# A change to a kernel

A Trainium2 kernel in raw Bass. Each change is traced through the code before it is run; then its result is given, and at the end why.

## The inputs

From the reference program:

~~~python
D_MODEL = 1024
BATCH = 1
SEQ = 1024
DEPTH = 1
DEC_BATCH = 8
DEC_SEQ = 8
PAST_LEN = 2048
PAGE_SIZE = 128
HEAD_DIM = 64
A_WIDTH = D_MODEL // 2
N_HEADS_A = A_WIDTH // HEAD_DIM
IDX_HEADS = 4
IDX_DIM = 64
IDX_SCALE = (IDX_HEADS * IDX_DIM) ** -0.5
ATT_SCALE = HEAD_DIM ** -0.5
TOPK_MAX = 256
Q_BLOCK = 128
REL_BUCKETS = 32
REL_MAX_DIST = 128
HEAD_B = 64
B_WIDTH = D_MODEL // 2
N_HEADS_B = B_WIDTH // HEAD_B
D_DECAY = 64
D_AAA = 64
D_GATE = 128
GN_EPS = 64e-5
D_FF = 4 * D_MODEL
RMS_EPS = 1e-6
RWKV_SPLIT = (B_WIDTH, D_DECAY, B_WIDTH, B_WIDTH, D_AAA, D_GATE)
RWKV_COLS = 3 * B_WIDTH + D_DECAY + D_AAA + D_GATE
RWKV_OFF = 3 * A_WIDTH + IDX_HEADS * IDX_DIM + IDX_DIM + IDX_HEADS
SPLIT_SIZES = (A_WIDTH, A_WIDTH, A_WIDTH, IDX_HEADS * IDX_DIM, IDX_DIM, IDX_HEADS, RWKV_COLS, D_MODEL, D_MODEL)
N_COLS = RWKV_OFF + RWKV_COLS + 2 * D_MODEL
kernel_name = 'hybrid_dsa_rwkv7_gated_step'
~~~

The reference program's inputs, by name, type and shape:

~~~text
x_prompt: float32 [1, 1024, 1024]
x_sample: float32 [8, 8, 1024]
cache_k: float32 [160, 128, 8, 64]
cache_v: float32 [160, 128, 8, 64]
cache_idx_k: float32 [160, 128, 64]
state_wkv: float32 [8, 8, 64, 64]
state_shift: float32 [8, 1024]
page_table: int32 [8, 16]
rel_bias: float32 [32, 8]
norm_mix: float32 [1024]
w_in: float32 [1024, 5700]
rwkv_mu: float32 [1792]
rwkv_w0: float32 [512]
rwkv_w2: float32 [64, 512]
rwkv_a0: float32 [512]
rwkv_a2: float32 [64, 512]
rwkv_g2: float32 [128, 512]
rwkv_k_k: float32 [512]
rwkv_k_a: float32 [512]
rwkv_r_k: float32 [8, 64]
rwkv_ln_w: float32 [512]
rwkv_ln_b: float32 [512]
w_branch_a: float32 [512, 1024]
w_branch_b: float32 [512, 1024]
w_out: float32 [1024, 1024]
norm_mlp: float32 [1024]
w_mlp_in: float32 [1024, 4096]
w_mlp_out: float32 [4096, 1024]
norm_final: float32 [1024]
~~~

## The kernel

This version passes the check below. Parts that the changes do not touch are left out, as marked.

~~~python
import itertools
from contextlib import ExitStack
import concourse.bass as bass
import numpy as np
from concourse import mybir
F32 = mybir.dt.float32
BF16 = mybir.dt.bfloat16
I32 = mybir.dt.int32
ALU = mybir.AluOpType
ACT = mybir.ActivationFunctionType
AX = mybir.AxisListType
ds = bass.ds
D = 1024
# ... lines 14 to 25 left out
FF = 4 * D
# ... lines 27 to 34 left out
class Prog:
# ... lines 36 to 46 left out
    def ps(self, name, shape, stack):
        return stack.enter_context(self.nc.psum_tensor(self._name(name), shape, F32))
    def sem(self, name):
        self.sems.append(self.counts.enter_context(self.nc.semaphore(self._name(name))))
        return self.sems[-1]
# ... lines 52 to 70 left out
class Chain:
    def __init__(self, eng, sem):
        self.eng, self.sem, self.n, self.seen = eng, sem, 0, 0
# ... lines 74 to 83 left out
    def restart(self):
        assert self.seen == self.n, "wait before the loop, and at the end of its body"
# ... lines 86 to 116 left out
SEARCHED = [i for i in range(NI) if (i + 1) * 128 > TOPK]
S_OFF = {i: sum((j + 1) * 128 for j in SEARCHED if j < i) for i in SEARCHED}
# ... lines 119 to 121 left out
def load_and_norm(nc, p, x_prompt, x_sample, state_shift, gain, w_in):
    own = ExitStack()
    RING = 4
# ... lines 125 to 131 left out
    const_made, neg_made, g_in, eps_set, squared, rooted, chain, scaled, h_turned, h_kept, x_turned, x_kept = (p.sem("ln_" + n) for n in (
# ... lines 133 to 137 left out
    with own, nc.Block() as block:
        @block.sync
        def _(sp):
            for n in range(NI):
                if n >= RING:
                    sp.wait_ge(scaled, n - RING + 1)
                    sp.wait_ge(x_turned, n - RING + 1)
# ... lines 145 to 149 left out
            sp.wait_ge(x_turned, NI - RING + 1)
# ... lines 151 to 166 left out
        def _(pe):
# ... lines 168 to 175 left out
            def turn_x(n):
# ... lines 177 to 183 left out
                ins.then_inc(x_turned, 1)
# ... lines 185 to 189 left out
        def _(act):
# ... lines 191 to 196 left out
            def keep_x(n):
                act.wait_ge(x_turned, n + 1)
# ... lines 199 to 247 left out
    rows = [p.shared[:, 4096 + n * NT:4096 + n * NT + NT] for n in range(3)]
# ... lines 249 to 252 left out
DIRECT, ROUNDS = 9, 30
# ... lines 254 to 264 left out
def project_score_select(nc, p, w_in, rel_bias, one_hot, idxk_prompt, idxk_sample, cache_idx_k, page_table, shift_prompt,
# ... lines 266 to 269 left out
    SLOTS, RING = W_SLOTS, 4
# ... lines 271 to 321 left out
    PAIRS, STEP, SELECT, ROUND, FINISH = 3 * CHUNK * NBK + 0.3, 1.84, 94.0, 8.0, 7.0
# ... lines 323 to 329 left out
        if step in BY_ACT2:
# ... lines 331 to 334 left out
    def target(u, step, c):
        rows = (low, gd) if u % 2 == 0 else (stage[:, 0, :], stage[:, 1, :])
        lower = step in ("P5", "P7", "P4")
        at = (2 if step in ("P6", "P3", "P5", "P7") else 0) + c
# ... lines 339 to 347 left out
    with own, nc.Block() as block:
        @block.sync
        def _(sp):
# ... lines 351 to 434 left out
            def pair_rows():
                for u, pair in enumerate(pairs[0:NPR - 1]):
# ... lines 437 to 440 left out
                    for n in range(2):
                        sp.dma_start(p.proj[pair[n][2]], rows[n][:, :]).then_inc(u_out[u % 2], 16)
# ... lines 443 to 459 left out
        def _(pool):
# ... lines 461 to 465 left out
            for n, x in enumerate((low, gd)):
                pool.wait_ge(S["kept"], 3 * (4 + n))
# ... lines 468 to 479 left out
        def _(pe):
            MM = nc.tensor.matmul
            def project():
                loads = [0] * SLOTS
                for n, (parts, width, _) in enumerate(blocks):
                    loads[n % SLOTS] += len(parts)
                    wk = w[:, n % SLOTS, :].rearrange("p (k c) -> p k c", k=KO)
                    for c, (t0, m) in enumerate(CHX):
                        q = 3 * n + c
                        for half in range(2):
# ... lines 490 to 492 left out
                            if half == 0 and q >= 2:
                                pe.wait_ge(S["kept"], q - 1)
# ... lines 495 to 513 left out
            def turn_kw():
                for g in range(3):
                    yield 17.0 + 1.2 * g
                    if g == 0:
                        pe.wait_ge(S["kept"], 3)
# ... lines 519 to 525 left out
            def dots_new():
                for u, (i, h, c, n) in enumerate(units):
                    yield NEW + ITEM * u
                    if u == 0:
                        pe.wait_ge(S["ki_in"], 32)
                        pe.wait_ge(S["kept"], 9)
# ... lines 532 to 580 left out
            def project_pairs():
# ... lines 582 to 584 left out
                for u in range(NPR):
# ... lines 586 to 589 left out
                    for step in STEPS:
                        for c in range(2):
                            yield unit_key(u, step, c)
                            if step == "P1" and c == 0:
# ... lines 594 to 596 left out
                                if u == 1:
                                    pe.wait_ge(S["kept"], 3 * NBK)
# ... lines 599 to 613 left out
        def _(act):
            def keep():
                for n, (_, width, blk) in enumerate(blocks):
                    m_ = n - 5
                    for c, (t0, m) in enumerate(CHX):
# ... lines 619 to 631 left out
                        nc.scalar.copy(dst[:, t0:t0 + m], B[0:width, 6 + q % 2, 0:m]).then_inc(S["kept"], 1)
                    if n in (3, 4):
                        continue
                    act.wait_ge(S["kept"], 3 * n + 3)
# ... lines 636 to 672 left out
            def keep_pairs():
                for u in range(NPR):
                    for step in BY_ACT2:
                        for c in range(2):
# ... lines 677 to 686 left out
                            nc.scalar.copy(target(u, step, c), product(u, step, c)).then_inc(S["u_act"], 1)
# ... lines 688 to 702 left out
        def _(dve):
# ... lines 704 to 724 left out
            for u, (i, h, c, n) in enumerate(units):
# ... lines 726 to 735 left out
                if h == IH - 1 and i < NI and c + n == (i + 1) * 128:
                    j, whole = SEARCHED.index(i), p.sc[:, S_OFF[i]:S_OFF[i] + (i + 1) * 128]
# ... lines 738 to 793 left out
            def finish():
                at = SELECT + ROUND * ROUNDS
                yield at
                for i in range(NI):
                    if i not in SEARCHED:
                        if i:
                            ch.mark(V.memset(p.mask[:, M_OFF[i]:M_OFF[i] + i * 128], 0.0))
                        ch.mark(V.tensor_copy(p.mask[:, M_OFF[i] + i * 128:M_OFF[i + 1]], p.neg_p[:, :]))
                for q, (j, m, x) in enumerate(tiles[-1:] + tiles[:-1]):
                    n = x.shape[1]
                    k = at + 1.0 + FINISH * q
                    a, t, r, c = above[0:m, 0:n], ties[0:m, 0:n], rank[0:m, 0:n], cnt[0:m, j:j + 1]
                    yield k
                    ch.done(V.tensor_scalar(a, x, p.hi[0:m, j:j + 1], 0.0, ALU.is_gt, ALU.add, accum_out=c))
                    yield k + 0.16 * FINISH
                    ch.mark(V.scalar_tensor_tensor(out=t, in0=x, scalar=p.lo[0:m, j:j + 1], in1=a,
                                                   op0=ALU.is_gt, op1=ALU.subtract))
                    ch.done(V.tensor_scalar(c, c, -1.0, float(TOPK), ALU.mult, ALU.add))
                    yield k + 0.32 * FINISH
                    ch.done(V.tensor_tensor_scan(r, t, zeros[0:m, 0:1].to_broadcast([m, n]), 0.0, ALU.add, ALU.add))
                    yield k + 0.6 * FINISH
                    ch.done(V.scalar_tensor_tensor(out=r, in0=r, scalar=c, in1=t, op0=ALU.is_le, op1=ALU.mult))
                    yield k + 0.74 * FINISH
                    ch.done(V.tensor_tensor(a, a, r, ALU.add))
                    yield k + 0.88 * FINISH
                    i = SEARCHED[j] if j < nj - 1 else None
                    out = msk[:, :] if i is None else p.mask[:, M_OFF[i]:M_OFF[i + 1]]
                    ins = V.tensor_scalar(out, a, 1.0, -NEG, ALU.subtract, ALU.mult)
                    if i is None:
                        ins.then_inc(S["s_mask"], 1)
                        dve.wait_ge(S["s_mask"], 1)
                    else:
                        ch.done(ins)
            def add_pairs():
                for u in range(NPR):
                    for step in BY_DVE2:
                        for c in range(2):
# ... lines 831 to 833 left out
                            to = target(u, step, c)
                            V.tensor_tensor(to, to, product(u, step, c), ALU.add).then_inc(S["u_dve"], 1)
# ... lines 836 to 850 left out
            def weight_sums():
                for u in range(NPR):
                    a11, a12, a21, a22, s1, s2, s4 = sides(u)
                    yield PAIRS - 5.0 if u == 0 else PAIRS + 9.1 if u == 1 else unit_key(u - 1, "P2", 0) + 0.02
                    dve.wait_ge(u_in[u % 2], 32 * (u // 2) + 32)
                    if u >= 2:
                        dve.wait_ge(S["u_made"], 14 * (u - 1))
                    ch.done(V.tensor_tensor(s1, a21, a22, ALU.add))
                    ch.mark(V.tensor_tensor(s2, s1, a11, ALU.subtract))
                    ch.done(V.tensor_tensor(a21, a11, a21, ALU.subtract))
                    V.tensor_tensor(s4, a12, s2, ALU.subtract).then_inc(S["u_summed"], 1)
# ... lines 862 to 868 left out
def rwkv_constants():
# ... lines 870 to 891 left out
    at, cols = {}, 0
    for n, a in parts.items():
        at[n] = (cols, cols + a.shape[1])
        cols += a.shape[1]
    return np.ascontiguousarray(np.concatenate(list(parts.values()), 1)), at
def weave(*streams):
    ahead = [[next(s), n, s] for n, s in enumerate(streams)]
    while ahead:
        first = min(ahead)
        try:
            first[0] = next(first[2])
        except StopIteration:
            ahead.remove(first)
def rwkv(nc, p, a, wkv_prompt, wkv_sample, const_d):
# ... lines 906 to 909 left out
    _, at = rwkv_constants()
# ... lines 911 to 935 left out
    rows = sb("k_b_v_rows", [128, 4, 3, 128])
# ... lines 937 to 959 left out
    AB, IB, SA = (2, 4, 2, 4), (7, 5), (3, 5)
# ... lines 961 to 972 left out
    before = [16 * sum(len(parts) for parts, _, _ in projection_blocks(w_in)[0:DIRECT][n::W_SLOTS]) for n in range(W_SLOTS)]
# ... lines 974 to 1020 left out
    with own, nc.Block() as block:
# ... lines 1022 to 1097 left out
        def _(pe):
# ... lines 1099 to 1204 left out
            def hop(i, L, s):
# ... lines 1206 to 1208 left out
                elif s == 1:
                    pe.wait_ge(S["h_kept"], i * 4 + L + 1)
                    pe.wait_ge(S["x_turned"], i * 4 + L + 1)
# ... lines 1212 to 1223 left out
            def level_x(i, L, l):
                pe.wait_ge(S["p_kept"], i * 2 * LV + 2 * l + L + 1)
                if l == 0:
                    pe.wait_ge(S["x_turned"], i * 4 + 2 + L + 1)
# ... lines 1228 to 1479 left out
        def _(act):
# ... lines 1481 to 1506 left out
            def shifted(x_, to, mu):
                xs_, ts_ = (y_[:, TP:NT].rearrange("p (b t) -> p b t", b=NB) for y_ in (x_, to))
                nc.scalar.mul(to[:, 1:TP], x_[:, 0:TP - 1], mu).then_inc(S["shifted"], 1)
# ... lines 1510 to 1686 left out
        def _(dve):
# ... lines 1688 to 1789 left out
            def turn_hop(i, L, s):
                dve.wait_ge(S["h_kept"], i * 4 + s + L + 1)
                V.transpose(xt[:, L, :, :].rearrange("p n c -> p (n c)"), x[:, L, :, :].rearrange("p n c -> p (n c)"))\
                    .then_inc(S["x_turned"], 1)
# ... lines 1794 to 1806 left out
            def keep_ends(i, g):
                f, ar = fs[i % 2], ars[i % 2]
                dve.wait_ge(S["e_made"], i * 4 + g + 1)
                cs, to = slice(4 * g, 4 * g + 4), slice(4 * (g % 2), 4 * (g % 2) + 4)
# ... lines 1811 to 1836 left out
            def sample(i, step):
# ... lines 1838 to 1843 left out
                both = slice(SA[0], SA[1] + 1, 2)
# ... lines 1845 to 1984 left out
def attention(nc, p, k_prompt, v_prompt, k_sample, v_sample, cache_k, cache_v, page_table):
# ... lines 1986 to 2016 left out
    R = p.ps("turned_or_scored_ps", [128, 4, 512], own)
# ... lines 2018 to 2041 left out
        cut = sorted({0, f, n} | {c for c, _ in P_CHUNKS[t]})
        return [(a, b, a >= f) for a, b in zip(cut, cut[1:])]
    with own, nc.Block() as block:
# ... lines 2045 to 2112 left out
        def _(pool):
# ... lines 2114 to 2121 left out
            for u in range(2 * NI * HP):
                i, t, h = u // (2 * NI), (u // 2) % NI, u % 2
                if u >= 3:
                    pool.wait_ge(S["kept"], u - 2)
# ... lines 2126 to 2129 left out
        def _(pe):
# ... lines 2131 to 2153 left out
            def turn_probs(G, h, g):
                i, t = divmod(G, NI)
                pe.wait_ge(S["exped"], 2 * G + h + 1)
                to = take_turn(i, ("p", t, h, g))
# ... lines 2158 to 2176 left out
            def prompt():
                for i in range(HP):
                    for m, (name, rows) in enumerate((("v", v), ("k", k))):
                        for g in range(3):
# ... lines 2181 to 2183 left out
                            to = take_turn(i, (name, g))
# ... lines 2185 to 2209 left out
            def turn_keys(b, j, c):
                J = b * NQ + j
# ... lines 2212 to 2215 left out
                to = take(("keys", J, c), S["kt_act" if c % 2 else "kt_dve"], 2 * J + c // 2 + 1)
# ... lines 2217 to 2220 left out
            def scores(b, j):
                J = b * NQ + j
# ... lines 2223 to 2226 left out
                to = take(("scores", b, j), S["masked"], J + 1)
# ... lines 2228 to 2230 left out
            def scores_new(b):
                if b == 0:
                    pe.wait_ge(S["new_k"], 16)
                to = take(("new", b), S["masked_new"], b + 1)
# ... lines 2235 to 2237 left out
            def turn_sample_probs(b, q_):
                pe.wait_ge(S["s_exped"], b + 1)
                to = take(("probs", b, q_), *((S["p_act"], 2 * b + q_ // 2 + 1) if q_ % 2 else
# ... lines 2241 to 2269 left out
            def new_values():
                yield 0.62
                pe.wait_ge(S["new_v"], 16)
                to = take("values", S["vn_made"], 1)
# ... lines 2274 to 2302 left out
        def _(act):
# ... lines 2304 to 2326 left out
            def exp(u):
# ... lines 2328 to 2330 left out
                act.wait_ge(S["kept"], u + 1)
# ... lines 2332 to 2356 left out
            def keep_keys():
                for J in range(NB * NQ):
                    b, j = divmod(J, NQ)
                    for c in (1, 3):
# ... lines 2361 to 2364 left out
                        nc.scalar.copy(ktb[:, J % 2, c, :], R[:, bank["keys", J, c], :]).then_inc(S["kt_act"], 1)
            def probs():
# ... lines 2367 to 2369 left out
                nc.scalar.copy(vn[0:TS, :], R[0:TS, bank["values"], :]).then_inc(S["vn_made"], 1)
                for b in range(NB):
# ... lines 2372 to 2375 left out
                    for q_ in (1, 3):
# ... lines 2377 to 2380 left out
                        nc.scalar.copy(pr[:, q_ * QP:q_ * QP + QP, :].rearrange("p g c -> p (g c)"),
                                       R[:, bank["probs", b, q_], :]).then_inc(S["p_act"], 1)
# ... lines 2383 to 2390 left out
        def _(dve):
# ... lines 2392 to 2401 left out
            def keep_chunk(G, n, h):
# ... lines 2403 to 2432 left out
                V.tensor_scalar(ng[:, s:s + 1], mx[:, h, 0:1], last, -1.0, ALU.max, ALU.mult).then_inc(S["kept"], 1)
# ... lines 2434 to 2465 left out
            def keep_keys():
                for J in range(NB * NQ):
                    b, j = divmod(J, NQ)
                    for c in (0, 2):
# ... lines 2470 to 2473 left out
                        V.tensor_copy(ktb[:, J % 2, c, :], R[:, bank["keys", J, c], :]).then_inc(S["kt_dve"], 1)
            def mask(b, j):
                J = b * NQ + j
# ... lines 2477 to 2531 left out
                    V.tensor_scalar(ar[:, :], OS, ris[:, s:s + 1], None, ALU.mult).then_inc(S["rows"], 1)
# ... lines 2533 to 2540 left out
class Halves:
# ... lines 2542 to 2547 left out
    def __init__(self, nc, p, own, tag, kinds, kts, slots, on_pool, ps):
        self.nc, self.p, self.kinds, self.kts, self.slots, self.on_pool, self.ps = nc, p, kinds, kts, slots, on_pool, ps
# ... lines 2550 to 2590 left out
    def multiply(self, pe, u, right, before=None, emptied=None, behind_first=None):
        a11, a12, s3, a22, s1, s2, s4 = self.sides(u)
        left = {"P1": a11, "P2": a12, "P3": s4, "P4": a22, "P5": s1, "P6": s2, "P7": s3}
        free = {"P1": (u - 1, "P4"), "P2": (u - 1, "P2"), "P5": (u - 1, "P3"), "P6": (u, "P1"), "P3": (u, "P5"),
                "P7": (u, "P6"), "P4": (u, "P7")}
        kt = self.kts[u]
        pe.wait_ge(*self.loaded(u))
        for step in self.STEPS:
            if step == "P5":
                pe.wait_ge(*self.weights_summed(u))
            for c in range(2):
# ... lines 2602 to 2604 left out
                elif n >= 0:
                    pe.wait_ge(*self.nth_kept(n, last, c))
                for k in range(kt):
                    if before and c == 0:
                        before(step, k)
                    ins = self.nc.tensor.matmul(self.ps[:, 2 * self.BANK[step] + c, 0:272], left[step][:, k, :],
# ... lines 2611 to 2616 left out
    def out(self, eng, u, step, c):
        eng.wait_ge(self.made, self.nth_made(u, step, c))
        return self.ps[:, 2 * self.BANK[step] + c, 0:272]
    @staticmethod
    def target(step, rows, c):
        a = 272 * c
        top, low = rows
        return {"P1": top[:, a:a + 272], "P2": top[:, a:a + 272], "P6": top[:, 544 + a:816 + a],
                "P3": top[:, 544 + a:816 + a], "P5": low[:, 544 + a:816 + a], "P7": low[:, 544 + a:816 + a],
                "P4": low[:, a:a + 272]}[step]
    def keep_by_act(self, act, u, rows, steps=BY_ACT):
        for step in steps:
            for c in range(2):
                self.nc.scalar.copy(self.target(step, rows, c), self.out(act, u, step, c)).then_inc(self.by_act, 1)
    def add_by_dve(self, dve, u, step, rows):
        for c in range(2):
            ps = self.out(dve, u, step, c)
            if step in self.BEFORE:
                dve.wait_ge(*self.nth_kept(u, self.BEFORE[step], c))
            to = self.target(step, rows, c)
            self.nc.vector.tensor_tensor(to, to, ps, ALU.add).then_inc(self.by_dve, 1)
class Quarters:
    ORDER = ("P1", "P6", "P7", "P4", "P5", "P2", "P3")
    STEPS = ("P1", "P2", "P5", "P6", "P3", "P7", "P4")
    RAW = ("P1", "P2", "P3")
    OPENS = ("P1", "P2", "P5")
    BEFORE = {"P2": "P1", "P3": "P6", "P7": "P5"}
    AFTER = {"P1": "P2", "P6": "P3", "P5": "P7"}
    SEQ = [(0, "P1"), (0, "P2"), (0, "P5")]
    for q in range(7):
        SEQ += [(q, "P6")] + [(q + 1, "P1")] * (q < 6) + [(q, "P3"), (q, "P7")]
        SEQ += [(q + 1, "P2"), (q + 1, "P5")] * (q < 6) + [(q, "P4")]
# ... lines 2649 to 2655 stand in the diff
    def nth(self, q, step):
        return self.SEQ.index((q, step))
    def product(self, r, q, step):
        return self.made, len(self.SEQ) * r + self.nth(q, step) + 1
    def kept(self, r, q, step):
        if (q, step) in self.ACTS:
            return self.by_act, len(self.ACTS) * r + self.ACTS.index((q, step)) + 1
        return self.by_dve, len(self.DVES) * r + self.DVES.index((q, step)) + 1
    def banks(self, q, step):
        if step == "P2":
            return 2, 3
        if step in ("P5", "P3"):
            return 4, 5
        return (0, 1) if q % 2 else (6, 7)
    def pair(self, ps, q, step):
        a, b = self.banks(q, step)
        return ps[:, a:b + 1, 0:272]
# ... lines 2673 to 2682 left out
    def part(base, step):
        k, t = {"P1": (0, 0), "P2": (0, 0), "P6": (0, 1), "P3": (0, 1), "P5": (1, 1), "P7": (1, 1), "P4": (1, 0)}[step]
        return base[:, 2 * k:2 * k + 2, 272 * t:272 * t + 272]
def right_sides(b, t1, t2, t4, kt):
    b11, b21 = b[:, 0:kt, 0:544], b[:, kt:2 * kt, 0:544]
    t3, b22 = b[:, 0:kt, 544:1088], b[:, kt:2 * kt, 544:1088]
    return {"P1": b11, "P2": b21, "P3": b22, "P4": t4, "P5": t1, "P6": t2, "P7": t3}
def merge_and_mlp(nc, p, x1, w_a, w_b, w_out, gain, w_1, w_2):
    own = ExitStack()
    H2, R, LO, HI = KO // 2, FF // D, slice(0, 544), slice(544, 1088)
    A, BR, OUT, ML = 0, H2, 2 * H2, 3 * H2
    N = ML + R * H2
    ps = p.ps("ps_mm", [128, 8, 512], own)
    d = Halves(nc, p, own, "mm", ["keep"] * (2 * H2) + ["add"] * (H2 + H2 * R), [HP // 2] * (2 * H2) + [H2] * (H2 + R * H2),
               [u % 3 for u in range(ML)] + [2, 1, 0, 2] * R, list(range(BR + 1, OUT)), ps)
# ... lines 2698 to 2711 left out
    flat = hm.rearrange("p k t -> p (k t)")
    quarter = {n: flat[:, 2048 * i:2048 * i + 2048].rearrange("p (k c) -> p k c", k=H2)
               for i, n in enumerate(("a11", "a12", "a21", "a22"))}
    corner = {"a11": (0, 0), "a12": (1, 0), "a21": (0, 1), "a22": (1, 1)}
    s1, s2 = (d.w[:, n, :].rearrange("p (k c) -> p k c", k=H2) for n in (1, 2))
    s4 = p.gate_side[:, 0:2048].rearrange("p (k c) -> p k c", k=H2)
    left = {"P1": quarter["a11"], "P6": s2, "P7": quarter["a21"], "P4": quarter["a22"], "P5": s1, "P2": quarter["a12"], "P3": s4}
    inner = [t.rearrange("p (n k c) -> p n k c", n=4, k=2) for t in (d.w[:, 0, :], d.s[:, 0:2048])]
    ring = [p.gate_side[:, 2048 + 544 * n:2592 + 544 * n] for n in range(5)] + [more[:, n, :] for n in range(4)]
    ring = [t.rearrange("p (k t) -> p k t", k=2) for t in ring]
    squares = p.gate_side[:, 0:1088].rearrange("p (a t) -> p a t", a=2)
    whole = yb.rearrange("p a (b t) -> p (a b) t", b=2)
# ... lines 2724 to 2738 stand in the diff
    moved = [p.sem(f"ml_moved{n}") for n in range(f.RING)]
    STEP, UNIT = 1.83, 25.6
    ROUND = 49 * STEP + H2 * UNIT
    def at(r, n):
        return ROUND * r + STEP * n
    def unit_at(u, step=None, c=0):
        k = 0 if step is None else 2 * d.STEPS.index(step) + c
        if u < ML:
            return UNIT * (u - ML) + STEP * k
        r, j = divmod(u - ML, H2)
        return at(r, 49) + UNIT * j + STEP * k
    def finished(r, n):
        return at(r, f.nth(3 + n // 2, ("P3", "P4")[n % 2]) + (2 if n == 7 else 1)) + 0.9
    def ready(eng, r, q):
        name = f.ORDER[q]
        if name in ("P1", "P4", "P2"):
            eng.wait_ge(q_scaled[{"P1": "a11", "P4": "a22", "P2": "a12"}[name]], 4 * r + 4)
        else:
            eng.wait_ge(l_summed, 4 * r + {"P5": 1, "P6": 2, "P7": 3, "P3": 4}[name])
    with own, nc.Block() as block:
        @block.sync
        def _(sp):
# ... lines 2761 to 2787 left out
            def weights():
                for r in range(R):
                    for n, q in (("a11", 0), ("a21", 2), ("a22", 3), ("a12", 5)):
                        if r:
                            yield at(r - 1, f.nth(q, "P4") + 1) + 0.3
                            sp.wait_ge(*f.product(r - 1, q, "P4"))
                            sp.wait_ge(l_summed, 4 * (r - 1) + {"a11": 3, "a12": 4, "a21": 3, "a22": 1}[n])
# ... lines 2795 to 2801 left out
            def second_weights():
                for r in range(R):
                    for j in range(H2):
                        u = ML + r * H2 + j
                        if j == 0:
                            yield at(r, f.nth(1, "P4") + 8)
                            sp.wait_ge(*f.product(r, 1, "P4"))
                            sp.wait_ge(l_summed, 4 * r + 4)
                        elif j == 1:
                            yield at(r, f.nth(4, "P4") + 1) + 0.1
                            sp.wait_ge(*f.product(r, 4, "P4"))
                        elif j == 2:
                            yield at(r, 49) + 0.1
# ... lines 2815 to 2819 left out
            def store_blocks():
                for b, n in enumerate(f.TURNED):
                    yield at(0, n) - 9.0
                    sp.wait_ge(x_turned, b + 1)
                    sp.dma_start(p.right_d[n], ring[b % f.RING]).then_inc(moved[b % f.RING], 16)
            def store_raw():
                for n, (q, step) in enumerate(f.SEQ):
                    if step in f.RAW:
                        yield 12.0 + 0.5 * n
                        sp.wait_ge(x_summed, 6)
                        sp.dma_start(p.right_d[n], f.part(x_right[f.ORDER[q]], {"P1": "P1", "P2": "P4", "P3": "P5"}[step]))\
                            .then_inc(x_raw, 16)
            def load_blocks():
                T = len(f.TURNED)
                for b in range(T, T + 49 * (R - 1)):
                    r, q, step = f.product_of(b)
                    br, bq, bstep = f.product_of(b - f.RING)
                    yield max(at(br, f.nth(bq, bstep) + 1) + 0.2, at(0, 49))
                    if b == T:
                        sp.wait_ge(x_raw, 16 * 21)
# ... lines 2840 to 2846 left out
        def _(pool):
# ... lines 2848 to 2856 left out
            def inner_sums(r, q):
                base, to = left[f.ORDER[q]], inner[q % 2]
# ... lines 2859 to 2869 left out
                G.tensor_tensor(to[:, 3, :, :], b12, to[:, 1, :, :], ALU.subtract).then_inc(e_summed, 1)
# ... lines 2871 to 2883 left out
        def _(pe):
# ... lines 2885 to 2892 left out
            def norm_sums(q):
                pe.wait_ge(sq_added, 4 * H2)
                pe.wait_ge(*f.kept(0, q, "P2"))
# ... lines 2896 to 2899 left out
            def product(r, q, step):
# ... lines 2901 to 2904 left out
                if step == "P5":
                    pe.wait_ge(e_summed, 7 * r + q + 1)
                if step == "P2":
                    if q:
                        pe.wait_ge(*f.kept(r, q - 1, "P2"))
# ... lines 2910 to 2913 left out
                elif step == "P5":
                    if q:
                        pe.wait_ge(*f.kept(r, q - 1, "P3"))
                    else:
                        pe.wait_ge(*d.nth_kept(was, "P3", 1))
                elif step == "P1":
                    if q >= 2:
                        pe.wait_ge(*f.kept(r, q - 2, "P4"))
                    elif q:
                        pe.wait_ge(*d.nth_kept(was, "P4", 1))
                    elif r:
                        pe.wait_ge(*f.kept(r - 1, 6, "P4"))
                else:
                    pe.wait_ge(*f.kept(r, q, {"P6": "P1", "P7": "P6", "P4": "P7", "P3": "P5"}[step]))
                n = f.nth(q, step)
                if r == 0 and step in f.RAW:
                    right = f.part(x_right[f.ORDER[q]], {"P1": "P1", "P2": "P4", "P3": "P5"}[step])
                    if q == 0:
                        pe.wait_ge(*d.nth_kept(OUT + 3, "P2", 1))
                    elif q == 1:
                        pe.wait_ge(x_summed, 2 if step == "P1" else 4)
                    else:
                        pe.wait_ge(x_summed, 5 if q == 2 else 6)
                else:
# ... lines 2938 to 2941 left out
                    else:
                        pe.wait_ge(x_turned, b + 1)
                sums = {"P5": 0, "P6": 1, "P7": 2, "P3": 3}
                for m, bank in enumerate(f.banks(q, step)):
                    for k in range(2):
                        c = slice(128 * m, 128 * m + 128)
# ... lines 2948 to 2952 left out
                        ins = nc.tensor.matmul(ps[:, bank, 0:272], w, right[:, k, :], start=(k == 0 and step in f.OPENS),
# ... lines 2954 to 2962 left out
            for r in range(R):
# ... lines 2964 to 2967 left out
                def hidden_ready(step, k):
                    if k == 0 and step in ("P1", "P2", "P3"):
                        pe.wait_ge(h_squared, 8 * r + 6)
                    if k in (0, 2) and step in ("P5", "P6", "P7", "P4"):
                        pe.wait_ge(h_summed, 8 * r + {"P5": (1, 2), "P6": (3, 4), "P7": (5, 6), "P4": (7, 8)}[step][k // 2])
                opened = {step: (f.kept(r, q, last),) * 2 for step, q, last in (("P1", 5, "P4"), ("P2", 6, "P2"), ("P5", 6, "P3"))}
# ... lines 2974 to 2977 left out
        def _(act):
# ... lines 2979 to 2985 left out
            def scale_weights():
                for r in range(R):
                    for n, q in (("a11", 0), ("a21", 2), ("a22", 3), ("a12", 5)):
                        yield at(r - 1, f.nth(q, "P4") + 8) if r else -80.0
# ... lines 2990 to 3006 left out
                                .then_inc(squared, 1)
                            n += 1
            def roots():
                for c, (q, b, t0, w) in enumerate(norm_cut):
                    yield at(0, f.nth(q, "P6") + 1) + 0.5 + 0.1 * c
                    act.wait_ge(eps_set, 1)
                    act.wait_ge(summed, c + 1)
                    nc.scalar.activation(rs[:, t0:t0 + w], ps[:, b, 0:w], ACT.Sqrt, bias=eps[:, 0:1], scale=1.0 / D)\
                        .then_inc(rooted, 1)
            def keep():
                for r in range(R):
# ... lines 3018 to 3023 stand in the diff
                    for n, part in enumerate(hidden):
                        yield finished(r, n) + 1.4
                        act.wait_ge(h_scaled, 8 * r + n + 1)
                        nc.scalar.activation(part, part, ACT.Square).then_inc(h_squared, 1)
            weave(scale_weights(), squares_of_x(), roots(), keep(), square_hidden())
        @block.vector
        def _(dve):
            V = nc.vector
            ch = Chain(dve, d.chain)
            def half_sums(b, sums, kt, sem):
                b11, b12, b21, b22 = b[:, 0:kt, LO], b[:, 0:kt, HI], b[:, kt:2 * kt, LO], b[:, kt:2 * kt, HI]
# ... lines 3035 to 3047 left out
            for j in range(H2):
# ... lines 3049 to 3054 left out
                for step in ("P3", "P7"):
                    d.add_by_dve(dve, u, step, rows)
                dve.wait_ge(gate_in[u % 2], 32 * (u // 2) + 32)
                dve.wait_ge(*d.nth_kept(u, "P7", 1))
# ... lines 3059 to 3062 left out
            for j in range(H2):
# ... lines 3064 to 3068 left out
                for step in ("P3", "P7"):
                    d.add_by_dve(dve, u, step, rows)
                dve.wait_ge(gate_in[u % 2], 32 * (u // 2) + 32)
                dve.wait_ge(*d.nth_kept(u, "P7", 1))
# ... lines 3073 to 3085 left out
            def merge_out():
                for j in range(H2):
                    u = OUT + j
                    for step in d.STEPS:
                        yield unit_at(u, step, 1) + STEP + 0.1
                        if j == 1 and step == "P1":
                            dve.wait_ge(x_in, 32)
                        d.add_by_dve(dve, u, step, (x1[:, j, :], x1[:, j + H2, :]))
                        if step == "P5" and u + 1 < ML:
                            d.sum_weights(dve, ch, u + 1)
                    if j < H2 - 1:
                        dve.wait_ge(*d.nth_kept(u, "P4", 1))
                        ch.mark(V.tensor_tensor(whole[:, j, :], x1[:, j + H2, HI], x1[:, j, HI], ALU.subtract))
            def x_sums():
                most, rest = slice(0, 3), slice(3, 4)
                t1, t2, t4 = (tm[:, n, :, :] for n in range(3))
                b11, b12, b21, b22 = x1[:, 0:4, LO], x1[:, 0:4, HI], x1[:, 4:8, LO], x1[:, 4:8, HI]
                yield unit_at(ML - 1, "P3", 0) + 1.0
                dve.wait_ge(d.made, d.nth_made(ML - 1, "P6", 1))
                V.tensor_tensor(t1[:, most, :], b12[:, most, :], b11[:, most, :], ALU.subtract).then_inc(x_summed, 1)
                yield unit_at(ML - 1, "P3", 1) + 1.0
                dve.wait_ge(x_summed, 1)
                V.tensor_tensor(t2[:, most, :], b22[:, most, :], t1[:, most, :], ALU.subtract).then_inc(x_summed, 1)
                yield 0.5
                dve.wait_ge(*d.nth_kept(ML - 1, "P4", 1))
                V.tensor_tensor(t1[:, rest, :], b12[:, rest, :], b11[:, rest, :], ALU.subtract).then_inc(x_summed, 1)
                dve.wait_ge(x_summed, 3)
                V.tensor_tensor(t2[:, rest, :], b22[:, rest, :], t1[:, rest, :], ALU.subtract).then_inc(x_summed, 1)
                yield 3.5
                ch.wait()
                V.tensor_tensor(whole[:, rest, :], b22[:, rest, :], b12[:, rest, :], ALU.subtract).then_inc(x_summed, 1)
                yield 6.0
                dve.wait_ge(x_summed, 4)
                V.tensor_tensor(t4, b21, t2, ALU.subtract).then_inc(x_summed, 1)
            def x_blocks():
                for b, n in enumerate(f.TURNED):
                    q, step = f.SEQ[n]
                    yield at(0, n) - 10.0
                    if q == 0:
                        dve.wait_ge(*d.nth_kept(OUT + 3, "P2", 1))
                    else:
                        dve.wait_ge(x_summed, 4 if q == 1 else 5 if q == 2 else 6)
                    if b >= f.RING:
                        dve.wait_ge(*f.product(*f.product_of(b - f.RING)))
                        dve.wait_ge(moved[b % f.RING], f.moved(b - f.RING))
                    base = x_right[f.ORDER[q]]
                    b11, b12, b21, b22 = (f.part(base, s) for s in ("P1", "P6", "P4", "P5"))
                    to = ring[b % f.RING]
                    if step in ("P6", "P4"):
                        other = f.block(0, f.nth(q, {"P6": "P5", "P4": "P6"}[step]))
                        dve.wait_ge(x_turned, other + 1)
                    u, v = {"P5": (b12, b11), "P7": (b22, b12), "P6": (b22, None), "P4": (b21, None)}[step]
                    V.tensor_tensor(to, u, ring[other % f.RING] if v is None else v, ALU.subtract).then_inc(x_turned, 1)
            def weight_sums():
                a11, a12, a21, a22 = (quarter[n] for n in ("a11", "a12", "a21", "a22"))
                for r in range(R):
                    yield at(r, 0) - 14.0
                    dve.wait_ge(d.made, 14 * (ML + (r - 1) * H2 + 2 if r else OUT + 3))
                    for n in ("a21", "a22"):
                        dve.wait_ge(q_scaled[n], 4 * r + 4)
                    V.tensor_tensor(s1, a21, a22, ALU.add).then_inc(l_summed, 1)
                    yield at(r, 0) + 0.2
                    dve.wait_ge(d.made, 14 * (ML + r * H2))
                    dve.wait_ge(q_scaled["a11"], 4 * r + 4)
                    dve.wait_ge(l_summed, 4 * r + 1)
                    V.tensor_tensor(s2, s1, a11, ALU.subtract).then_inc(l_summed, 1)
                    yield at(r, 4)
                    V.tensor_tensor(a21, a11, a21, ALU.subtract).then_inc(l_summed, 1)
                    yield at(r, 14)
                    dve.wait_ge(q_scaled["a12"], 4 * r + 4)
                    if r:
                        dve.wait_ge(*f.product(r - 1, 6, "P4"))
                    else:
                        dve.wait_ge(sq_added, 4 * H2)
                    dve.wait_ge(l_summed, 4 * r + 2)
                    V.tensor_tensor(s4, a12, s2, ALU.subtract).then_inc(l_summed, 1)
            def rstds():
                for c, (q, b, t0, w) in enumerate(norm_cut):
                    yield at(0, f.nth(q, "P6") + 3) + 5.0 * c * (c < 2)
                    dve.wait_ge(rooted, c + 1)
                    V.reciprocal(rs[:, t0:t0 + w], rs[:, t0:t0 + w]).then_inc(rstd, 1)
            def gather():
                for r in range(R):
                    for q, step in f.DVES:
                        yield at(r, f.nth(q, step) + (2 if (q, step) == (6, "P4") else 1)) + 0.1
                        name = f.ORDER[q]
                        dve.wait_ge(*f.product(r, q, step))
                        if r == 0 and q == 4:
                            dve.wait_ge(x_raw, 16 * 21)
                        to = f.part(target[name], step)
                        of = to
                        if step in f.BEFORE:
                            dve.wait_ge(*f.kept(r, q, f.BEFORE[step]))
                        elif name in source:
                            of = f.part(source[name], step)
# ... lines 3181 to 3196 stand in the diff
                        yield finished(r, n)
# ... lines 3198 to 3203 stand in the diff
                        else:
                            dve.wait_ge(*f.kept(r, 3 + n // 2, "P2"))
                        by = rs[:, t].rearrange("p (o t) -> p o t", o=1).to_broadcast([128, 2, 544])
                        V.scalar_tensor_tensor(out=part, in0=part, scalar=0.0, in1=by, op0=ALU.max, op1=ALU.mult)\
                            .then_inc(h_scaled, 1)
            def hidden_sums():
                t1, t2, t4 = (tm[:, n, :, :] for n in range(3))
                up, dn = slice(0, 2), slice(2, 4)
                for r in range(R):
                    for n, (kind, rows) in enumerate((("t1", up), ("t1", dn), ("t2", up), ("t2", dn), ("t3", up), ("t3", dn),
                                                      ("t4", up), ("t4", dn))):
                        yield finished(r, 7) + (1.3, 2.4, 2.5, 2.6, 12.0, 12.1, 15.0, 16.4)[n]
                        if n < 2:
                            dve.wait_ge(h_squared, 8 * r + 7 + n)
                        if kind == "t1":
                            ins = V.tensor_tensor(t1[:, rows, :], c12[:, rows, :], c11[:, rows, :], ALU.subtract)
                        elif kind == "t2":
                            dve.wait_ge(h_summed, 8 * r + n - 1)
                            ins = V.tensor_tensor(t2[:, rows, :], c22[:, rows, :], t1[:, rows, :], ALU.subtract)
                        elif kind == "t3":
                            ins = V.tensor_tensor(c12[:, rows, :], c22[:, rows, :], c12[:, rows, :], ALU.subtract)
                        else:
                            dve.wait_ge(h_summed, 8 * r + 4)
                            ins = V.tensor_tensor(t4[:, rows, :], c21[:, rows, :], t2[:, rows, :], ALU.subtract)
                        ins.then_inc(h_summed, 1)
            def second():
                for r in range(R):
                    for j in range(H2):
                        u = ML + r * H2 + j
                        if j == 0:
                            yield at(r, f.nth(6, "P6") + 1) + 0.9
                            dve.wait_ge(*f.product(r, 5, "P4"))
                            d.sum_weights(dve, ch, u)
                        for step in d.STEPS:
                            yield unit_at(u, step, 1) + STEP + 0.1
                            if step == "P1":
                                dve.wait_ge(*d.nth_kept(u - H2, "P4", 1))
# ... lines 3241 to 3247 stand in the diff
    own = ExitStack()
    rows = p.sb("y_rows", [128, 4, D], stack=own)
    gain_rows = p.sb("gain_of_columns", [128, D], stack=own)
    sq = p.sb("squares", [128, 2, D], stack=own)
    ss, rt, rv = (p.sb(n, [128, NI + 1], stack=own) for n in ("sum_of_squares", "root", "root_inverse"))
    eps = p.sb("eps", [128, 1], stack=own)
    ps = p.ps("y_ps", [128, 4, D], own)
    gain_in, eps_set, turned, squared, rooted, chain, kept = (
        p.sem("yo_" + n) for n in ("gain_in", "eps_set", "turned", "squared", "rooted", "chain", "kept"))
    out = [p.sem(f"yo_out{n}") for n in range(4)]
    yp = y_prompt.rearrange("b t d -> (b t) d")
# ... lines 3259 to 3261 left out
    with own, nc.Block() as block:
# ... lines 3263 to 3267 left out
        def _(pe):
            for n in range(N):
                if n >= 4:
                    pe.wait_ge(kept, n - 3)
                for k in range(KO):
                    ins = nc.tensor.transpose(ps[0:W[n], n % 4, k * 128:k * 128 + 128],
# ... lines 3274 to 3276 left out
        def _(act):
            def square(n):
                act.wait_ge(turned, n + 1)
                nc.scalar.activation(sq[0:W[n], n % 2, :], ps[0:W[n], n % 4, :], ACT.Square,
# ... lines 3281 to 3290 left out
        def _(dve):
            ch = Chain(dve, chain)
            dve.wait_ge(gain_in, 16)
            for n in range(N):
# ... lines 3295 to 3298 left out
                nc.vector.scalar_tensor_tensor(out=rows[0:W[n], n % 4, :], in0=ps[0:W[n], n % 4, :],
                                               scalar=rv[0:W[n], n:n + 1], in1=gain_rows[0:W[n], :], op0=ALU.mult,
                                               op1=ALU.mult).then_inc(kept, 1)
        @block.sync
        def _(sp):
            sp.dma_start(gain_rows[:, :], bass.AP(gain.tensor, 0, [[0, 128], [1, D]])).then_inc(gain_in, 16)
            for n in range(N):
                sp.wait_ge(kept, n + 1)
# ... lines 3307 to 3382 left out
~~~

## The check

Each version is built for the chip and then run in the instruction-level simulator with its race detector on. The run must end, and the outputs must be finite and agree with the reference within bounds. A version can fail by a data race, a semaphore race, a deadlock, NaN or inf, wrong values, a read of memory that it has not written, or a refusal by the build. The simulator fills memory that was never written with NaN and refuses most reads of bytes that still belong to an earlier tile. The race detector takes semaphore waits and drains, with what follows from them, as order. Queue order serves between TensorE's matmuls and transposes, except in the row-tile case below; on another engine it does not order a compute instruction's write after an earlier compute instruction's read, whatever the distance. It also counts as data races, when nothing orders them, two engines on one PSUM bank and 32-partition quadrant, reads included; two matmuls from different row tiles of one tiling mode into one bank and quadrant; and two Pool instructions in which different Q7 cores both read or both write the same 16 partitions, the cores being counted from each operand's start partition. A wait on an engine's compute instruction covers its earlier compute instructions. Most reads of SBUF or PSUM bytes last written under another tensor's name are refused, padding included.

## Change 1, to the kernel above

~~~diff
--- before.py
+++ after.py
@@ -2649,7 +2649,7 @@
     TURNED = [n for n, (_, step) in enumerate(SEQ) if step not in ("P1", "P2", "P3")]
     ACTS, DVES = [], []
     for q, step in SEQ:
-        (ACTS if ORDER[q] == "P1" and step in ("P1", "P5", "P6", "P4") else DVES).append((q, step))
+        (ACTS if ORDER[q] in ("P1", "P5") and step in ("P1", "P5", "P6", "P4") else DVES).append((q, step))
     RING = 9
     def __init__(self, p, tag):
         self.made, self.by_act, self.by_dve = (p.sem(f"{n}_{tag}") for n in ("made", "kept_act", "kept_dve"))
@@ -2724,15 +2724,15 @@
     x_right = {"P1": x1[:, 0:4, LO], "P2": x1[:, 4:8, LO], "P3": x1[:, 4:8, HI], "P5": tm[:, 0, :, :], "P6": tm[:, 1, :, :],
                "P7": whole, "P4": tm[:, 2, :, :]}
     c11, c12, c21, c22 = hid[:, 0:4, LO], hid[:, 0:4, HI], hid[:, 4:8, LO], hid[:, 4:8, HI]
-    target = {"P1": c11, "P6": c12, "P7": c22, "P4": c21, "P5": c12, "P2": c11, "P3": c12}
+    target = {"P1": c11, "P6": c12, "P7": c22, "P4": c21, "P5": whole, "P2": c11, "P3": c12}
     source = {"P6": c11, "P7": c12, "P4": c22}
     hidden = [c[:, rows, :] for c in (c21, c22, c11, c12) for rows in (slice(0, 2), slice(2, 4))]
     norm_cut = [(2, 2, 0, 512), (2, 3, 512, 512), (3, 2, 1024, 64)]
     rw_in, x_in, g_in, eps_set, a_sums, b_sums, a_gated, b_low, m_ready, squared, sq_added, summed, rooted, rstd = (
         p.sem("mm_" + n) for n in ("rw_in", "x_in", "g_in", "eps_set", "a_sums", "b_sums", "a_gated", "b_low", "m_ready", "squared",
                                    "sq_added", "summed", "rooted", "rstd"))
-    x_summed, x_turned, x_raw, l_summed, e_summed, pool_chain, h_scaled, h_squared, h_summed = (
-        p.sem("ml_" + n) for n in ("x_summed", "x_turned", "x_raw", "l_summed", "e_summed", "pool_chain", "h_scaled",
+    x_summed, x_turned, x_raw, spread, l_summed, e_summed, pool_chain, h_scaled, h_squared, h_summed = (
+        p.sem("ml_" + n) for n in ("x_summed", "x_turned", "x_raw", "spread", "l_summed", "e_summed", "pool_chain", "h_scaled",
                                    "h_squared", "h_summed"))
     gate_in = [p.sem(f"mm_gate_in{n}") for n in range(2)]
     q_in, q_scaled = ({n: p.sem(f"ml_{what}_{n}") for n in quarter} for what in ("in", "scaled"))
@@ -3018,6 +3018,8 @@
                     for q, step in f.ACTS:
                         yield at(r, f.nth(q, step) + 1) + 0.1
                         act.wait_ge(*f.product(r, q, step))
+                        if r == 0 and q == 4:
+                            act.wait_ge(x_raw, 16 * 21)
                         nc.scalar.copy(f.part(target[f.ORDER[q]], step), f.pair(ps, q, step)).then_inc(f.by_act, 1)
             def square_hidden():
                 for r in range(R):
@@ -3181,16 +3183,23 @@
                             dve.wait_ge(*f.kept(r, q - 1, step))
                             if step in f.AFTER:
                                 dve.wait_ge(*f.kept(r, q - 1, f.AFTER[step]))
-                        elif name in ("P5", "P3"):
-                            dve.wait_ge(*f.kept(r, q - 2, f.AFTER.get(step, step)))
+                        elif name == "P3":
+                            dve.wait_ge(spread, 4 * r + 4)
                         elif name == "P2":
                             dve.wait_ge(*f.kept(r, 0, step))
                             if step in f.AFTER:
                                 dve.wait_ge(*f.kept(r, 0, f.AFTER[step]))
-                        if name == "P5":
-                            both = f.part(c22, step)
-                            V.tensor_tensor(both, both, f.pair(ps, q, step), ALU.add)
                         V.tensor_tensor(to, of, f.pair(ps, q, step), ALU.add).then_inc(f.by_dve, 1)
+            def spread_product():
+                for r in range(R):
+                    for n in range(4):
+                        rows = slice(2 * (n % 2), 2 * (n % 2) + 2)
+                        yield (finished(r, 2 + n) - 0.05 if n < 2 else at(r, f.nth(5, ("P6", "P3")[n - 2]) + 1) + 0.9)
+                        if n < 2:
+                            dve.wait_ge(*f.kept(r, 4, ("P3", "P4")[n]))
+                            dve.wait_ge(*f.kept(r, 4, ("P2", "P7")[n]))
+                        to = (c22, c12)[n // 2][:, rows, :]
+                        V.tensor_tensor(to, to, whole[:, rows, :], ALU.add).then_inc(spread, 1)
             def finish():
                 for r in range(R):
                     for n in range(8):
@@ -3198,6 +3207,8 @@
                         part, t = hidden[n], (LO, HI, LO, HI)[n // 2]
                         if r == 0 and n < 3:
                             dve.wait_ge(rstd, 2 + n // 2)
+                        if n in (2, 3):
+                            dve.wait_ge(spread, 4 * r + n - 1)
                         dve.wait_ge(*f.kept(r, 3 + n // 2, ("P3", "P4")[n % 2]))
                         if n % 2:
                             dve.wait_ge(*f.kept(r, 3 + n // 2, "P7"))
@@ -3241,7 +3252,7 @@
                             d.add_by_dve(dve, u, step, (x1[:, j, :], x1[:, j + H2, :]))
                             if step == "P5" and j + 1 < H2:
                                 d.sum_weights(dve, ch, u + 1)
-            weave(merge_out(), x_sums(), x_blocks(), weight_sums(), rstds(), gather(), finish(), hidden_sums(),
+            weave(merge_out(), x_sums(), x_blocks(), weight_sums(), rstds(), gather(), spread_product(), finish(), hidden_sums(),
                   second())
             dve.wait_ge(*d.nth_kept(N - 1, "P4", 1))
 def norm_rows_out(nc, p, x, gain, y_prompt, y_sample):
~~~

### Trace

1. The diff, in order.
- `Quarters.ACTS/DVES`: steps P1, P5, P6, P4 of outer product "P5" (q=4) move from DVE to ACT.
- `target["P5"]`: was c12, becomes `whole` (a view of yb).
- New semaphore `spread`.
- ACT `keep`: wait on `x_raw` 336 at r=0, q=4.
- `gather`: the "P5" waits and its extra add into c22 go; name "P3" now waits `spread` at 4r+4.
- New DVE stream `spread_product`: four adds per round, c22 rows 0:2, c22 rows 2:4, c12 rows 0:2, c12 rows 2:4, each incrementing `spread`.
- `finish`: n=2,3 wait `spread` 4r+1, 4r+2.
- `weave` gains the stream.

2. SEQ positions. Three openers take 0..2. For each q the block starts at 3+7q: (q,P6)=3+7q, (q+1,P1)=4+7q, (q,P3)=5+7q, (q,P7)=6+7q, (q+1,P2)=7+7q, (q+1,P5)=8+7q, (q,P4)=9+7q. Last block: (6,P6)=45, P3=46, P7=47, P4=48, so 49 steps, matching `at(r, 49)`. For q=4: P1=25, P2=28, P5=29, P6=31, P3=33, P7=34, P4=37. ORDER[4]="P5", ORDER[5]="P2", ORDER[6]="P3".

3. Are the quarters of `whole` each written before they are added to? ACT copies P1 to (0,0), P5 to (1,1), P6 to (0,1), P4 to (1,0). DVE then adds P2, P3, P7; BEFORE makes these wait `kept` of P1, P6, P5, which `kept` now resolves to `by_act` since ACTS holds them. All four quarters are complete, and the PE bank waits go through the same `kept`, so they follow the move. Closed.

4. Does ACT overwrite `whole` while the right side of q=2 (x_right["P7"]) is still wanted? In round 0 its readers are the q=2 matmuls of P1, P2 and P3, the last (2,P3) at 19; DVE `x_blocks`; and the raw stores. ACT's first write waits product (0,4,P1) at 25, which follows the matmuls. PE waited on `x_turned` for the q=2 blocks, which covers the DVE reads, and the new `act.wait_ge(x_raw, 16 * 21)` covers the stores. For r≥1, product (r,4,P1) waits kept(r,2,P4), a DVE instruction after the previous round's `spread` adds. Closed.

5. Is c22 safe under the spread? Add n=0 waits kept(r,4,P3) and kept(r,4,P2); n=1 waits kept(r,4,P4) (ACT) and kept(r,4,P7) (DVE). The q=3 gathers that read c22 as source end at (3,P4)=30; (4,P3) at 33 and (4,P7) at 34 are later DVE instructions whose waits cover them. c12 was last read as source in q=2, also covered. Values: c22 becomes U3+P5 after c21 took U3, and c12 becomes U2+P5, the same sums as the removed lines gave. `finish` n=2 needs `spread` 4r+1 and n=3 needs 4r+2, matching the c22 halves. All operands of the spread adds are SBUF tensors, legal on DVE.

6. Is each `spread` wait preceded on the DVE by the adds it counts? The only increments are in `spread_product`, on DVE itself, so a wait on the same queue passes only if the adds were issued earlier. `weave` picks the smallest key, so the keys decide. For r=0, STEP=1.83:
- add n=0: finished(0,2)-0.05 = at(34)+0.85 = 62.22+0.85 = 63.07.
- `finish` n=2: 63.12, after it. Good.
- add n=1: finished(0,3)-0.05 = at(38)+0.85 = 70.39; `finish` n=3 at 70.44. Good.
- add n=2: `at(r, f.nth(5, "P6") + 1) + 0.9`: nth=38, 71.37+0.9 = 72.27.
- add n=3: nth(5,P3)=40, at(41)+0.9 = 75.03+0.9 = 75.93.

7. The gather waiting on 4r+4. DVES includes (6,P1), ORDER[6]="P3". Its key is at(nth+1)+0.1 with nth=39: at(40)+0.1 = 73.20+0.1 = 73.30. P1 is not in BEFORE and "P3" is not in `source` (P6, P7, P4), so the branch `elif name == "P3": dve.wait_ge(spread, 4 * r + 4)` is taken: in round 0 a wait for 4.

8. Could the gather stream lag so that add n=3 is emitted first? Its keys rise with SEQ; the entry before is (5,P6)=38 at at(39)+0.1 = 71.47. After that, its pending key is 73.30. `spread_product` emits n=2 at 72.27 and then holds 75.93. `min(ahead)` takes 73.30 before 75.93 whatever the other streams hold. So the DVE queue holds: adds n=0,1,2 (spread=3), then a wait for spread ≥ 4, then much later add n=3.

9. Can anything else raise `spread` to 4? The printed code increments it only in `spread_product`, and the printed ACT, PE, sync and Pool changes never do. The Trainium skill's PSUM page states that the VectorE queue is strict FIFO, so add n=3 cannot pass the wait. DVE stops with `spread` at 3 in round 0; PE then lacks kept(0,6,P1) for (6,P6) and stops too.

10. Does an earlier hang or fault intervene on ACT? Copy (4,P6) has key at(32)+0.1 = 58.66, before the square of n=1 at 59.03; (4,P4) at 69.64 precedes the square of n=3 at 71.84. Their `h_scaled` partners on DVE need only earlier work: kept products, `rstd` 2 for n=1 and `spread` 2 for n=3. No earlier cycle is seen.

11. Weighing. The data ordering around `whole`, c22 and c12 holds in the printed lines. The queue order in steps 7 to 9 is fixed when the program is made, so DVE waiting for its own later increment is met on every schedule, in the first round. The forecast is a deadlock.

Verdict before the run: it deadlocks (chance of passing: 3 in 100).

### Result

The version deadlocked.

~~~text
DeadlockException: Deadlock detected!
simulate(): machine quiescent with 22 timeline(s) still parked — deadlock:
  core 0 I-21321: parked on SemWait { wait: SyncWait { sync_type: semaphore, id: 250, ant_name: Some("ml_x_turned"), wait_mode: sem_ge_imm, wait_value: Some(27), wait_reg: None }, receive_overhead_ns: 0 }
  core 0 I-21887: parked on SemWait { wait: SyncWait { sync_type: semaphore, id: 124, ant_name: Some("made_mm"), wait_mode: sem_ge_imm, wait_value: Some(210), wait_reg: None }, receive_overhead_ns: 35 }
  core 0 I-22975: parked on SemWait { wait: SyncWait { sync_type: semaphore, id: 111, ant_name: Some("kept_dve_ml"), wait_mode: sem_ge_imm, wait_value: Some(33), wait_reg: None }, receive_overhead_ns: 12 }
  core 0 I-25392: parked on SemWait { wait: SyncWait { sync_type: semaphore, id: 244, ant_name: Some("ml_h_scaled"), wait_mode: sem_ge_imm, wait_value: Some(5), wait_reg: None }, receive_overhead_ns: 8 }
[cut]
~~~

## Trying a fix

Steps 6 to 9 found it: the gather's (6,P1) wait for `spread` 4 (key 73.30) precedes add n=3 (75.93). `kept_dve_ml` 33 is (5,P3), which product (6,P5) awaits, earlier than step 9's (6,P6). `ml_h_scaled` 5 awaits `finish` n=4. The message is cut.

~~~diff
--- before.py
+++ after.py
@@ -3195,5 +3195,5 @@
                     for n in range(4):
                         rows = slice(2 * (n % 2), 2 * (n % 2) + 2)
-                        yield (finished(r, 2 + n) - 0.05 if n < 2 else at(r, f.nth(5, ("P6", "P3")[n - 2]) + 1) + 0.9)
+                        yield (finished(r, 2 + n) - 0.05 if n < 2 else at(r, f.nth(5, "P6") + 1) + 0.9)
                         if n < 2:
                             dve.wait_ge(*f.kept(r, 4, ("P3", "P4")[n]))
~~~

Both c12 adds now have key 72.27, ahead of the (6,P1) gather at 73.30, and every round shifts all keys alike, so `spread` reaches 4r+4 before its wait. Add n=3 needs only rows 2:4 of `whole`, whose completion add n=1 already awaited, and the old c12 readers are covered by the same waits. Counts and space stay unchanged. The remaining risk is a race or left-out use of yb that the deadlock hid. Chance of passing: 88 in 100.

The patched version passed the check.

The run confirms that four `spread` increments now precede the (6,"P1") wait; the patched version was not run on a chip. The patch cures the fault and keeps the whole change. It gives up the gap that placed add n=3 behind two gathers. The code shows another place: `part` puts "P1" in rows 0:2, so that gather could wait for `4 * r + 3` while the "P5" and "P4" gathers, which write rows 2:4, keep `4 * r + 4`; "P7" is in `BEFORE`, does not take this branch and waits for "P5" instead. That variant was not run.

## Why change 1 failed

The deciding rule comes from the code, where `weave` resumes the smallest key, together with the Trainium skill's PSUM page, which says the VectorE queue is strict FIFO. Before the change, the name "P3" waited for `f.kept(r, q - 2, ...)`, entries of (4, ...) that `gather` itself had emitted earlier in `SEQ` order. A chip would hang by the same order (not run).

The trace in hindsight. The forecast was right, and by the real cause; steps 6 to 9 decided it. Step 9 is false in one detail: "PE then lacks kept(0,6,P1) for (6,P6)". That wait would be for 32. PE halts earlier in its order, at (6,"P5"), SEQ position 43, whose `pe.wait_ge(*f.kept(r, q - 1, "P3"))` asks for 33. The patched version shows that the accesses to `whole`, c22 and c12 examined in steps 3 to 5 satisfy the checker. The verdict rested on no left-out line.

To carry over. When streams are merged by numeric keys and one stream waits on a semaphore that another stream of the same engine increments, compute the keys of the last counted increment and of the first wait, and check that the increment is emitted first.
